# A change to a kernel

A Trainium2 kernel in raw Bass. Each change is traced through the code before it is run; then its result is given, and at the end why.

## The inputs

From the reference program:

~~~python
D_MODEL = 1024
BATCH = 1
SEQ = 128
DEPTH = 2
DEC_BATCH = 1
DEC_SEQ = 256
PAST_LEN = 128
GRID_W = 64
EPS = 1e-6
MLA_HEADS = 16
Q_RANK = 384
KV_RANK = 128
NOPE_DIM = 64
ROPE_DIM = 32
V_DIM = 64
ROPE_THETA = 10000.0
Q_BLOCK = 128
SSD_HEADS = 16
SSD_HEAD_DIM = 64
SSD_INNER = SSD_HEADS * SSD_HEAD_DIM
SSD_GROUPS = 2
SSD_STATE = 128
SSD_CONV_W = 5
SSD_CHUNK = 128
SSD_XBC = SSD_INNER + 2 * SSD_GROUPS * SSD_STATE
CONV_CH = 1024
CONV_W = 31
PEER_HEADS = 8
PEER_DQ = 256
N_KEYS = 128
N_EXPERTS = N_KEYS * N_KEYS
PEER_TOPK = 16
PEER_BLOCK = 128
N_BRANCH = 3
OFF_CQ = 0
OFF_CKV = OFF_CQ + Q_RANK
OFF_KR = OFF_CKV + KV_RANK
OFF_Z = OFF_KR + ROPE_DIM
OFF_XBC = OFF_Z + SSD_INNER
OFF_DT = OFF_XBC + SSD_XBC
OFF_GLU = OFF_DT + 2 * SSD_HEADS
N_IN = OFF_GLU + 2 * CONV_CH
kernel_name = "hybrid_mla_ssd_conv_peer_diffusion_step"
~~~

The reference program's inputs, by name, type and shape:

~~~text
x_prompt: float32 [1, 128, 1024]
x_sample: float32 [1, 256, 1024]
c: float32 [1, 1024]
cache_ckv: float32 [1, 2, 128, 128]
cache_krope: float32 [1, 2, 128, 32]
state_ssd_fwd: float32 [1, 2, 16, 64, 128]
state_ssd_bwd: float32 [1, 2, 16, 64, 128]
c_ctx: float32 [1024]
w_mod: float32 [2, 1024, 6144]
b_mod: float32 [2, 6144]
g_norm1: float32 [2, 1024]
g_norm2: float32 [2, 1024]
w_in: float32 [2, 1024, 5184]
w_gate: float32 [2, 1024, 3072]
b_gate: float32 [2, 3072]
g_q_norm: float32 [2, 384]
w_uq: float32 [2, 384, 1536]
g_kv_norm: float32 [2, 128]
w_ukv: float32 [2, 128, 2048]
w_attn_out: float32 [2, 1024, 1024]
ssd_conv_w: float32 [2, 5, 1536]
ssd_conv_b: float32 [2, 1536]
ssd_dt_bias: float32 [2, 2, 16]
ssd_a_log: float32 [2, 2, 16]
ssd_d: float32 [2, 16]
g_ssd_norm: float32 [2, 1024]
w_ssd_out: float32 [2, 1024, 1024]
cv_dw_w: float32 [2, 31, 1024]
cv_dw_b: float32 [2, 1024]
cv_ln_g: float32 [2, 1024]
cv_ln_b: float32 [2, 1024]
w_cv_pw2: float32 [2, 1024, 1024]
w_out: float32 [2, 1024, 1024]
w_peer_q: float32 [2, 1024, 2048]
peer_keys: float32 [2, 2, 128, 128]
peer_u: float32 [2, 16384, 1024]
peer_v: float32 [2, 16384, 1024]
g_final: float32 [1024]
~~~

## The kernel

This version passes the check below. Parts that the changes do not touch are left out, as marked.

~~~python
import math
from contextlib import ExitStack
import numpy as np
import concourse.bass as bass
from concourse import mybir
ALU = mybir.AluOpType
ACT = mybir.ActivationFunctionType
AX = mybir.AxisListType
F32 = mybir.dt.float32
U32 = mybir.dt.uint32
P = 128
D = 1024
KD = D // P
DEPTH = 2
T = 3
TOK = T * P
EPS = 1e-6
# ... lines 18 to 26 left out
SLOTS = PH * TOPK
NEG = -3.0e38
XIN, XOUT = 2 + P + 2 + 2 * P + 2, P + 2 + 2 * P
UIN, UOUT = 15 + P + 15 + 2 * P + 15, P + 15 + 2 * P
RING = 3
CHUNK = KD * 512
# ... lines 33 to 35 left out
V_GQ, V_CW, V_CB, V_UW, V_UB, V_LG, V_LB, V_GS, V_BG = 0, 3, 63, 75, 323, 331, 339, 347, 355
# ... lines 37 to 45 left out
        self.names, self.by, self.banks, self.before = [], [], [], []
# ... lines 47 to 74 left out
FIRST = 4
# ... lines 76 to 121 left out
    t, d, _ = u
# ... lines 123 to 177 left out
    for step, h in attention_order():
# ... lines 179 to 195 left out
    for step, u in ssd_order():
# ... lines 197 to 201 left out
        elif step not in ("AB0", "AB1"):
# ... lines 203 to 216 left out
    for step, i in front_order():
# ... lines 218 to 236 left out
    for step, t, i in expert_order():
# ... lines 238 to 251 left out
BATCH = 4
NB = SLOTS // BATCH
# ... lines 254 to 286 left out
    at = {}
# ... lines 288 to 319 left out
def expert_order():
    m = 0
    for t in range(T):
# ... lines 323 to 331 left out
        def due(b):
            if t == 0 and b < FIRST_TODO:
                return own * b / (FIRST_TODO - 1)
            if t == 0:
                return own + (total - own) * (b + 1 - FIRST_TODO) / (NB - 2 - FIRST_TODO)
            return total * (b + 1) / (NB - 4)
        for b in range(NB):
            yield "DOTS", t, b
            us = tuple(u for u in range(len(quads)) if first[u] // BATCH == b + 1)
            if us:
                yield "SPREAD", t, us
            for _ in range(QUERIES[b] if t == 0 and b < len(QUERIES) else 0):
                yield "PQ", None, QUERY_ORDER[m]
                m += 1
# ... lines 346 to 357 stand in the diff
        if step == "PQ":
            held.append((step, t, i))
            continue
        yield step, t, i
        if step == "SUM":
# ... lines 363 to 366 left out
class Sems:
    def __init__(self, nc, names):
        self.all = {n: nc.alloc_semaphore(n) for n in names}
    def __getitem__(self, name):
        return self.all[name]
    def span(self):
        ids = [s.num for s in self.all.values()]
        assert max(ids) - min(ids) + 1 == len(ids)
        return range(min(ids), max(ids) + 1)
class Steps:
    def __init__(self, sem):
        self.sem, self.n = sem, 0
    def __call__(self, ins):
        ins.then_inc(self.sem, 1)
        self.n += 1
        return self.n
class Kernel:
    def __init__(self, nc, io):
        self.nc, self.io = nc, io
# ... lines 386 to 389 left out
        self.hT = nc.alloc_sbuf_tensor("hT", [P, KD, TOK], F32)
        self.hn = nc.alloc_sbuf_tensor("hn", [P, T, D], F32)
        self.vec = nc.alloc_sbuf_tensor("vec", [P, N_VEC], F32)
        self.row = nc.alloc_sbuf_tensor("row", [P, N_ROW], F32)
        self.st = nc.alloc_sbuf_tensor("st", [P, 64], F32)
        self.pool_n = 30300
        self.ring0 = RING * CHUNK
        self.arena = nc.alloc_sbuf_tensor("arena", [P, self.ring0 + self.pool_n], F32)
        self.ps = [nc.alloc_psum_tensor(f"bank{b}", [P, 512], F32) for b in range(BANKS)]
        self.cT = self.st[:, 40:40 + 2 * KD].rearrange("p (k c) -> p k c", k=KD)
        self.ident = self.C[:, C_ID:C_ID + P]
        self.ones = self.C[:, C_ONE:C_ONE + P]
        self.tri = [self.C[:, C_TF:C_TF + P], self.C[:, C_TB:C_TB + P]]
        self.eps = self.C[:, C_EPS:C_EPS + 1]
        self.one = self.C[:, C_EPS + 1:C_EPS + 2]
        gather = [f"rows_landed{s}" for s in range(ROWS)]
# ... lines 406 to 411 stand in the diff
    def at(self, off, *shape):
        n = int(np.prod(shape))
        assert off + n <= self.pool_n, (off, shape)
        v = self.arena[:, self.ring0 + off:self.ring0 + off + n]
        if len(shape) == 2:
            v = v.rearrange("p (a b) -> p a b", a=shape[0])
        if len(shape) == 3:
            v = v.rearrange("p (a b c) -> p a b c", a=shape[0], b=shape[1])
        return v
    def late_rows(self):
        return [self.at(self.pool_n - 1536 + 512 * i, 512)[0:2, :] for i in range(3)]
    def h2(self, t):
        return self.at(25600, D) if t == 0 else self.hn[:, t, :]
    def place(self, chunk):
        n = self.chunks.index(chunk)
        beside = n == self.extra or (self.layer and n == RING)
        return (RING if beside else self.turn(n) % RING) * CHUNK
# ... lines 429 to 433 left out
    def load_weights(self, sp, l, upto):
        io = self.io
        while self.loaded < min(upto, len(self.chunks)):
# ... lines 437 to 445 left out
            src, width = {
                "big": (io["w_big"], CHUNK), "again": (io["w_big"], CHUNK), "small": (io["w_small"], KD * 64),
                "uq": (io["w_uq"], KQ * 512), "ukv": (io["w_ukv"], 2048)}[kind]
            s = self.place(self.chunks[n])
            src = src[bass.ds(l, 1), i].rearrange("a p n -> p (a n)")
            sp.dma_start(self.arena[:, s:s + width], src).then_inc(self.S[f"weights_landed{r % RING}"], 16)
            self.loaded += 1
    def load_extra(self, sp, l):
        s = self.place(self.chunks[self.extra])
        src = self.io["w_big"][bass.ds(l, 1), self.chunks[self.extra][1]].rearrange("a p n -> p (a n)")
        sp.dma_start(self.arena[:, s:s + CHUNK], src).then_inc(self.S["extra_weights_landed"], 16)
    def load_ahead(self, sp, l):
        for n in range(AHEAD):
            assert self.chunks[n] == ("big", W_MOD + n)
            src = self.io["w_big"][bass.ds(l, 1), W_MOD + n].rearrange("a p n -> p (a n)")
            sp.dma_start(self.arena[:, n * CHUNK:(n + 1) * CHUNK], src).then_inc(self.ahead[n], 16)
# ... lines 462 to 486 left out
        ins.then_inc(self.S["psum_full"], 1)
    def took(self, ins, name):
        by, n = self.G.taken(name)
        self.takes[by] += 1
# ... lines 491 to 508 stand in the diff
    K.dve_steps = steps
    with nc.Block() as block:
        @block.sync
        def _(sp):
            if l:
                K.loaded = AHEAD
            else:
                sp.dma_start(K.cT.rearrange("p a b -> p (a b)"), io["c_rows"]).then_inc(S["c_landed"], 16)
                K.load_weights(sp, l, 1)
# ... lines 518 to 525 stand in the diff
            K.load_weights(sp, l, FIRST + 3)
        @block.scalar
        def _(act):
            if l == 0:
                act.wait_ge(S["c_landed"], 16)
# ... lines 531 to 537 stand in the diff
                K.wait_full(act, name)
                for k in range(4):
                    ins = nc.scalar.activation(K.hT[:, k, t * P:(t + 1) * P], K.bank(name)[:, k * P:(k + 1) * P], ACT.Identity,
                                               scale=mcol[:, KD + k, min(t, 1):min(t, 1) + 1], bias=mcol[:, k, min(t, 1):min(t, 1) + 1])
                K.took(ins, name)
        @block.tensor
        def _(pe):
            if l == 0:
                pe.wait_ge(S["silu_c"], 1)
            for what, i in first_norm_order():
                if what == "mod":
                    modulation_pe(K, pe, i)
                else:
                    t, c = i
                    pe.wait_ge(K.consts, 16)
                    pe.wait_ge(S["h_ready"], t + 1)
                    K.wait_bank(pe, ("n1", t, c))
                    for k in range(4):
                        f = (4 * c + k) * P
                        mm = nc.tensor.transpose(K.bank(("n1", t, c))[:, k * P:(k + 1) * P], K.hn[:, t, f:f + P], K.ident)
                    K.full(mm)
            pe.wait_ge(S["mod_scaled"], 2)
            K.wait_bank(pe, ("modT", 0))
            for j in range(2 * KD):
                mm = nc.tensor.transpose(K.bank(("modT", 0))[:, 2 * j:2 * j + 2], rows[0:2, j * P:(j + 1) * P],
                                         K.C[0:2, C_ID:C_ID + 2])
            K.full(mm)
        @block.vector
# ... lines 566 to 575 stand in the diff
                for j in range(4):
                    ins = nc.vector.tensor_copy(r[:, j * P:(j + 1) * P], K.bank(("mod", n))[32 * j:32 * j + 2, 0:P])
                K.took(ins, ("mod", n))
                K.wait_taken(dve, ("mod", n))
                k = steps(nc.vector.tensor_tensor(r, r, brow[0:2, n * 512:(n + 1) * 512], ALU.add))
                dve.wait_ge(S["dve_step"], k)
                if n >= 2:
                    nc.vector.scalar_tensor_tensor(out=r, in0=r, scalar=1.0, in1=grow[0:2, (n - 2) * 512:(n - 1) * 512],
                                                   op0=ALU.add, op1=ALU.mult).then_inc(S["mod_scaled"], 1)
            K.wait_full(dve, ("modT", 0))
            K.took(nc.vector.tensor_copy(mcol.rearrange("p a b -> p (a b)"), K.bank(("modT", 0))[:, 0:4 * KD]), ("modT", 0))
            K.wait_taken(dve, ("modT", 0))
            for t in range(T):
                name = ("n1", t, 1)
                K.wait_full(dve, name)
                for k in range(4):
                    ins = nc.vector.tensor_scalar(K.hT[:, 4 + k, t * P:(t + 1) * P], K.bank(name)[:, k * P:(k + 1) * P],
                                                  mcol[:, KD + 4 + k, min(t, 1):min(t, 1) + 1],
                                                  mcol[:, 4 + k, min(t, 1):min(t, 1) + 1], ALU.mult, ALU.add)
                K.took(ins, name)
# ... lines 596 to 604 left out
class LateModulation:
    def __init__(self, K, r, bias, gain):
        self.K, self.r, self.bias, self.gain = K, r, bias, gain
# ... lines 608 to 610 left out
    def load_bias(self, sp, l, n):
        K = self.K
        if n > FIRST:
            sp.wait_ge(K.S["mod_done"], n - FIRST)
        rows = K.io["mod_rows"]
        sp.dma_start(self.bias, rows[bass.ds(l, 1), n * 512:(n + 1) * 512].to_broadcast([2, 512])).then_inc(K.S["bias_landed"], 16)
        if self.scales(n):
            g = 7 * D + (n - 8) * 512
            sp.dma_start(self.gain, rows[bass.ds(l, 1), g:g + 512].to_broadcast([2, 512])).then_inc(K.S["bias_landed"], 16)
    def store(self, sp, n):
        K = self.K
        sp.wait_ge(K.S["mod_done"], n - FIRST + 1)
        sp.dma_start(K.io["mod_scratch"][:, n * 512:(n + 1) * 512], self.r).then_inc(K.S["mod_stored"], 16)
    def take(self, act, n):
        K = self.K
        K.wait_full(act, ("mod", n))
        if n > FIRST:
            act.wait_ge(K.S["mod_stored"], 16 * (n - FIRST))
# ... lines 629 to 632 left out
    def finish(self, pool, n):
        K = self.K
        K.wait_taken(pool, ("mod", n))
        pool.wait_ge(K.S["bias_landed"], 16 * sum(1 + self.scales(i) for i in range(FIRST, n + 1)))
# ... lines 637 to 644 left out
    return bass.AP(tensor=t.tensor, offset=v * D, ap=[[0, P], [6 * D, 2], [1, D]])
def norm_act_stats(K, act, sq, which, before=0):
    nc, S = K.nc, K.S
    for t in range(T):
        if t:
            act.wait_ge(S["stats_sq"], 3 * before + t)
        nc.scalar.activation(sq, K.x[:, t, :], ACT.Square,
                             accum_out=K.st[:, 8 * which + t:8 * which + t + 1]).then_inc(S["stats_sq"], 1)
    act.wait_ge(S["stats_var"], before + 1)
    nc.scalar.activation(K.st[:, 8 * which + 3:8 * which + 6], K.st[:, 8 * which:8 * which + 3],
                         ACT.Sqrt).then_inc(S["stats_sqrt"], 1)
def norm_stats_dve(K, dve, which, before=0):
    nc, S = K.nc, K.S
    s = K.st[:, 8 * which:8 * which + 3]
    dve.wait_ge(S["stats_sq"], 3 * before + 3)
    nc.vector.tensor_scalar(s, s, 1.0 / D, EPS, ALU.mult, ALU.add).then_inc(S["stats_var"], 1)
    dve.wait_ge(S["stats_sqrt"], before + 1)
    r = K.st[:, 8 * which + 3:8 * which + 6]
    dve.wait_ge(S["dve_step"], K.dve_steps(nc.vector.reciprocal(r, r)))
def norm_apply_dve(K, dve, mrow, srow, tiles):
    nc, S = K.nc, K.S
    for t in tiles:
# ... lines 667 to 669 left out
        dve.wait_ge(S["dve_step"], n)
        nc.vector.tensor_tensor(K.h2(t), K.h2(t), srow[:, c, :], ALU.add).then_inc(S["h_ready"], 1)
# ... lines 672 to 686 left out
A_CQKV, A_KRDT, A_Z, A_XBC, A_UIN = 0, 1536, 1728, 4800, 9432
# ... lines 688 to 692 left out
def taps(K, dve, dst, src, wcol, bcol, width, length, m, done, ms):
    nc, S = K.nc, K.S
    before = {}
    for k in range(width):
        for j in ms:
            o, i = dst[j] if isinstance(dst, list) else dst[:, j, :], src[:, j % m, k:k + length]
            w = K.vec[:, wcol + width * j + k:wcol + width * j + k + 1]
            if k:
                dve.wait_ge(S["dve_step"], before[j])
# ... lines 702 to 712 left out
def conv_rows(K):
    rows = K.at(A_UIN, KD, UIN)
    return [rows[:, (k - 2) % KD, 0:UOUT] for k in range(KD)]
def long_convolution(K, dve):
    uin, first = K.at(A_UIN, KD, UIN), K.at(A_CONV, 2, UOUT)
    rows = [first[:, 0, :], first[:, 1, :]] + conv_rows(K)[2:]
# ... lines 719 to 724 left out
def rope(K, dve, src, dst, scratch, heads, t, done=None):
    nc, S, steps = K.nc, K.S, K.dve_steps
# ... lines 727 to 735 left out
    dve.wait_ge(S["dve_step"], n)
    n = steps(nc.vector.tensor_tensor(dst, src, cc, ALU.mult))
    dve.wait_ge(S["dve_step"], n)
# ... lines 739 to 745 left out
def project_in(K, l):
    nc, S, io = K.nc, K.S, K.io
# ... lines 748 to 753 left out
    steps = K.dve_steps
    st = K.st
    with nc.Block() as block:
        @block.sync
        def _(sp):
            K.load_weights(sp, l, K.chunks.index(("big", W_Z + 1)) + 4)
        @block.gpsimd
        def _(pool):
            for a, b in ((0, 2), (2 + P, 4 + P), (XIN - 2, XIN)):
                nc.gpsimd.memset(xin[:, :, a:b], 0.0)
            for a, b in ((0, 15), (15 + P, 30 + P), (UIN - 15, UIN)):
                last = nc.gpsimd.memset(uin[:, :, a:b], 0.0)
            last.then_inc(S["pads"], 1)
        @block.tensor
        def _(pe):
            def by_tokens(name, chunk, width, t):
                w = K.weights(chunk, KD, width)
                K.wait_bank(pe, name)
                for k in range(KD):
                    mm = nc.tensor.matmul(K.bank(name)[:, 0:width], K.hT[:, k, t * P:(t + 1) * P], w[:, k, :],
                                          start=k == 0, stop=k == KD - 1)
                K.full(mm)
            def by_features(name, chunk, m):
                w = K.weights(chunk, KD, 512)
                K.wait_weights(pe, chunk)
                K.wait_bank(pe, name)
                for k in range(KD):
                    mm = nc.tensor.matmul(K.bank(name)[:, 0:TOK], w[:, k, m * P:(m + 1) * P], K.hT[:, k, :],
                                          start=k == 0, stop=k == KD - 1)
                K.full(mm)
            for m in range(KD):
                by_features(("gt", m), ("big", W_GLU + 2 * (m // 4)), m % 4)
                by_features(("a", m), ("big", W_GLU + 2 * (m // 4) + 1), m % 4)
            K.wait_weights(pe, ("big", W_CQKV))
            for t in range(T):
                by_tokens(("cqkv", t), ("big", W_CQKV), 512, t)
            K.wait_weights(pe, ("small", 0))
            for t in range(T):
                by_tokens(("krdt", t), ("small", 0), 64, t)
            for m in range(XC):
                by_features(("xbc", m), ("big", W_XBC + m // 4), m % 4)
            for h in range(2):
                K.wait_weights(pe, ("big", W_Z + h))
                for t in range(T):
                    by_tokens(("z", h, t), ("big", W_Z + h), 512, t)
        @block.scalar
        def _(act):
# ... lines 801 to 808 left out
            for t in range(T):
                K.wait_taken(act, ("cqkv", t))
                nc.scalar.activation(squares[:, t, 0:Q_RANK], cqkv[:, t, 0:Q_RANK], ACT.Square,
                                     accum_out=st[:, 16 + t:17 + t])
                nc.scalar.activation(squares[:, t, Q_RANK:512], cqkv[:, t, Q_RANK:512], ACT.Square,
                                     accum_out=st[:, 19 + t:20 + t]).then_inc(S["sq_ready"], 1)
# ... lines 815 to 818 left out
            nc.scalar.activation(st[:, 16:22], st[:, 16:22], ACT.Sqrt).then_inc(S["ln_std"], 1)
            act.wait_ge(S["pads"], 1)
            def silu(m):
                act.wait_ge(S["x_conv_done"], m + 1)
                nc.scalar.activation(xbc[:, m, :], xbc[:, m, :], ACT.Silu,
                                     bias=K.vec[:, V_CB + m:V_CB + m + 1]).then_inc(S["x_silu"], 1)
# ... lines 825 to 841 left out
        def _(dve):
# ... lines 843 to 863 left out
            nc.vector.tensor_scalar(st[:, 19:22], st[:, 19:22], 1.0 / KV_RANK, EPS, ALU.mult, ALU.add).then_inc(S["lat_var"], 1)
            convolve(CONV_SCALE)
            dve.wait_ge(S["ln_std"], 1)
            dve.wait_ge(S["dve_step"], steps(nc.vector.reciprocal(st[:, 16:22], st[:, 16:22])))
# ... lines 868 to 888 left out
def attention(K, l):
    nc, S, io = K.nc, K.S, K.io
# ... lines 891 to 905 left out
    steps = K.dve_steps
    st = K.st
    SC = QK ** -0.5
    late = LateModulation(K, *[K.hn[0:2, 0, 512 * i:512 * (i + 1)] for i in range(2)], K.hn[0:2, 1, 0:512])
    with nc.Block() as block:
        @block.gpsimd
        def _(pool):
            for n in LATE_ATTENTION:
                late.finish(pool, n)
        @block.sync
        def _(sp):
            late.load_bias(sp, l, LATE_ATTENTION[0])
            sp.dma_start(ckvT[:, P:2 * P], io["cache_kvT"][bass.ds(l, 1)].rearrange("a p n -> p (a n)")).then_inc(S["ctx_loads"], 16)
            sp.dma_start(krT[NOPE:QK, P:2 * P], io["cache_krT"][bass.ds(l, 1)].rearrange("a p n -> p (a n)")).then_inc(S["ctx_loads"], 16)
            K.wait_taken(sp, ("krdt", T - 1))
            sp.dma_start(io["new_krope"][bass.ds(l, 1)].rearrange("a p n -> p (a n)"), krdt[:, 0, 0:ROPE]).then_inc(S["stores"], 16)
            sp.wait_ge(S["kv_ready"], 3)
            sp.dma_start(io["new_ckv"][bass.ds(l, 1)].rearrange("a p n -> p (a n)"), cqkv[:, 0, Q_RANK:512]).then_inc(S["stores"], 16)
            for n in LATE_ATTENTION:
                K.load_weights(sp, l, K.chunks.index(("big", W_MOD + n)) + 4)
                late.store(sp, n)
                if n < LATE_ATTENTION[-1]:
                    late.load_bias(sp, l, n + 1)
            K.load_weights(sp, l, K.chunks.index(("ukv", 0)) + 4)
            sp.wait_ge(S["stores"], 32)
        @block.scalar
        def _(act):
# ... lines 933 to 950 left out
            for step, h in attention_order():
# ... lines 952 to 956 left out
                if step == "SB":
# ... lines 958 to 961 left out
                    for name, a, z, j in pieces:
                        d = 0 if name == "SA" else 512
                        ins = nc.scalar.activation(pr[:, h % 2, d + a:d + z], K.bank((name, h))[:, a:z], ACT.Exp,
                                                   bias=mx[:, h % 2, j:j + 1], scale=SC,
                                                   accum_out=sm[:, h % 2, j:j + 1])
# ... lines 967 to 1122 left out
def ssd(K, l):
    nc, S, io = K.nc, K.S, K.io
# ... lines 1125 to 1143 left out
    steps = K.dve_steps
# ... lines 1145 to 1154 left out
    with nc.Block() as block:
# ... lines 1156 to 1192 left out
        def _(sp):
            def modulation(n):
                if n < LATE_SSD[-2]:
                    K.load_weights(sp, l, K.chunks.index(("big", W_MOD + max(n + 1, LATE_SSD[2]))) + 1)
                late.store(sp, n)
                late.load_bias(sp, l, n + 1)
                if n >= LATE_SSD[-2]:
                    K.load_weights(sp, l, K.chunks.index(("big", W_MOD + n + 1)) + 1)
            late.load_bias(sp, l, LATE_SSD[0])
            sp.dma_start(H, io["h0T"][bass.ds(l, 1)].rearrange("a p n -> p (a n)").rearrange("p (d n) -> p d n", d=2)).then_inc(S["ctx_loads"], 16)
            modulation(LATE_SSD[0])
            for step, u in ssd_order():
                if step == "MOD":
                    modulation(u)
                if step == "CS" and u[0] == 0:
                    K.wait_taken(sp, ("CS", u))
                    dst = io["new_state"][bass.ds(l, 1), u[1]].rearrange("a p n -> p (a n)")[:, u[2] * 512:(u[2] + 1) * 512]
                    sp.dma_start(dst, outs[:, u[2], :]).then_inc(S["stores"], 16)
            sp.wait_ge(S["stores"], 32 + 64)
# ... lines 1212 to 1337 left out
        def _(dve):
# ... lines 1339 to 1341 left out
            dve.wait_ge(S["dve_step"], n)
            nc.vector.scalar_tensor_tensor(out=ab, in0=raw, scalar=-1.0, in1=raw, op0=ALU.mult, op1=ALU.max).then_inc(S["dt_abs"], 1)
            n = steps(nc.vector.tensor_scalar(dt, raw, 0.0, None, ALU.max))
            dve.wait_ge(S["dve_step"], n)
            dve.wait_ge(S["dt_ln"], 1)
            n = steps(nc.vector.tensor_tensor(dt, dt, ab, ALU.add))
            dve.wait_ge(S["dve_step"], n)
# ... lines 1349 to 1371 left out
            for step, u in ssd_order():
# ... lines 1373 to 1386 left out
                if step == "YD":
                    dve.wait_ge(S["skip_ready"], t + 1)
                    if (t, g) in y_last:
                        dve.wait_ge(S["dve_step"], y_last[(t, g)])
# ... lines 1391 to 1398 left out
                if step == "CS":
                    K.wait_full(dve, name)
                    if t == 0:
                        if n_out >= 2:
                            dve.wait_ge(S["stores"], 32 + 32)
                        K.took(nc.vector.tensor_copy(outs[:, g, :], b[:, :]), name)
                        n_out += 1
                    else:
# ... lines 1407 to 1411 left out
                        dve.wait_ge(S["dve_step"], n)
# ... lines 1413 to 1423 left out
def branches(K, l):
    nc, S, io = K.nc, K.S, K.io
# ... lines 1426 to 1442 left out
    steps = K.dve_steps
    st = K.st
    srcs = [oT, yT, uT]
    late = LateModulation(K, *K.late_rows())
    with nc.Block() as block:
        @block.gpsimd
        def _(pool):
            for t in range(T):
                nc.gpsimd.tensor_tensor(y[:, t, :], y[:, t, :], z[:, t, :], ALU.mult).then_inc(S["y_ready"], 1)
            for n in LATE_BRANCHES:
                late.finish(pool, n)
        @block.sync
        def _(sp):
            for n in LATE_BRANCHES:
                K.load_weights(sp, l, K.chunks.index(("big", W_MOD + n)) + 4)
                late.store(sp, n)
            K.load_weights(sp, l, K.chunks.index(("big", W_BR + 4)) + 1)
            sp.wait_ge(S["y_ready"], 3)
            K.wait_taken(sp, ("br", 0, 0, 3))
            K.load_extra(sp, l)
            K.load_weights(sp, l, K.chunks.index(("big", W_BR + 11)) + 1)
            sp.wait_ge(S["mod_stored"], 16 * (12 - FIRST))
            K.wait_full(sp, ("yT", KD - 1))
            sp.wait_ge(S["uT_ready"], 1)
            for v, dst in zip((4, 3), norm2_rows(K)):
                sp.dma_start(dst, spread(io, v)).then_inc(S["norm_rows"], 16)
            K.wait_full(sp, ("br", 1, 1, 3))
            sp.dma_start(gate_rows(K), spread(io, 2)).then_inc(S["loads3"], 16)
            K.load_weights(sp, l, K.chunks.index(("big", W_PQ)) + 1)
        @block.scalar
        def _(act):
            for t in range(T):
                act.wait_ge(S["y_ready"], t + 1)
                act.wait_ge(S["stats_sq"], 3 + t)
                nc.scalar.activation(sqt, y[:, t, :], ACT.Square, accum_out=st[:, 24 + t:25 + t]).then_inc(S["stats_sq"], 1)
            for n in LATE_BRANCHES:
                late.take(act, n)
            for i, (br, h, m) in enumerate(BRANCH_ORDER):
                if i == 2:
                    act.wait_ge(S["stats_var"], 2)
                    nc.scalar.activation(st[:, 27:30], st[:, 24:27], ACT.Sqrt).then_inc(S["stats_sqrt"], 1)
                for k in range(KD) if (br, h, m) == (1, 0, 0) else ():
                    K.wait_full(act, ("yT", k))
                    K.took(nc.scalar.activation(yT[:, k, :], K.bank(("yT", k))[:, 0:TOK], ACT.Copy,
                                                scale=K.vec[:, V_GS + k:V_GS + k + 1]), ("yT", k))
# ... lines 1488 to 1491 left out
                if i < 4:
                    K.wait_taken(act, name)
                    nc.scalar.activation(gs[:, i % 2, :], early[:, m, :], ACT.Sigmoid, bias=K.vec[:, c:c + 1]).then_inc(S["early_open"], 1)
                else:
                    K.wait_full(act, name)
                    K.took(nc.scalar.activation(gs[:, i % 2, :], K.bank(name)[:, 0:TOK], ACT.Sigmoid,
                                                bias=K.vec[:, c:c + 1]), name)
                if LN_AFTER.get((br, h, m)) == "mu":
# ... lines 1500 to 1502 left out
                    for k in range(KD):
                        nc.scalar.activation(squ[:, k, :], uc[k], ACT.Square).then_inc(S["squares"], 1)
                if LN_AFTER.get((br, h, m)) == "var":
# ... lines 1506 to 1508 left out
                    for k in range(KD):
                        for a, e, b0 in ((0, P, 0), (P + 15, UOUT, P)):
                            ins = nc.scalar.activation(uT[:, k, b0:b0 + e - a], uc[k][:, a:e], ACT.Silu,
                                                       scale=K.vec[:, V_LG + k:V_LG + k + 1], bias=K.vec[:, V_LB + k:V_LB + k + 1])
                    ins.then_inc(S["uT_ready"], 1)
        @block.tensor
        def _(pe):
            for n in LATE_BRANCHES:
                modulation_pe(K, pe, n)
            for br, h, m in BRANCH_ORDER:
                for k in range(KD) if (br, h, m) == (1, 0, 0) else ():
                    pe.wait_ge(S["yn_ready"], 3)
                    K.wait_bank(pe, ("yT", k))
                    for t in range(T):
                        mm = nc.tensor.transpose(K.bank(("yT", k))[:, t * P:(t + 1) * P], y[:, t, k * P:(k + 1) * P], K.ident)
                    K.full(mm)
                for what, name, src in (("g", ("gate", br, h, m), K.hT), ("o", ("br", br, h, m), srcs[br])):
                    if what == "g" and (br, h) == (0, 0):
                        continue
                    if what == "o" and h == 0 and m == 0:
                        if br == 0:
                            K.wait_taken(pe, ("PV", HEADS - 2))
                        if br == 1:
                            K.wait_taken(pe, ("yT", KD - 1))
                        if br == 2:
                            pe.wait_ge(S["uT_ready"], 1)
                    branch_pe(K, pe, name, W_BR + 4 * br + 2 * h + (what == "o"), src)
                if (br, h, m) in LN_AFTER:
                    name = (LN_AFTER[br, h, m], 0)
                    K.wait_bank(pe, name)
                    parts = sums[:2] if name[0] == "mu" else sums[2:]
                    pe.wait_ge(S["part_sums"], 2 if name[0] == "mu" else 3)
                    for part in parts:
                        mm = nc.tensor.matmul(K.bank(name)[:, 0:UOUT], K.ones, part, start=part is parts[0], stop=part is parts[-1])
                    K.full(mm)
        @block.vector
        def _(dve):
            for i, (br, h, m) in enumerate(BRANCH_ORDER):
                if i == 1:
                    dve.wait_ge(S["stats_sq"], 6)
                    nc.vector.tensor_scalar(st[:, 24:27], st[:, 24:27], 1.0 / D, EPS, ALU.mult, ALU.add).then_inc(S["stats_var"], 1)
                if i == 4:
                    dve.wait_ge(S["stats_sqrt"], 2)
                    dve.wait_ge(S["dve_step"], steps(nc.vector.reciprocal(st[:, 27:30], st[:, 27:30])))
                    for t in range(T):
                        nc.vector.tensor_scalar(y[:, t, :], y[:, t, :], st[:, 27 + t:28 + t], None, ALU.mult).then_inc(S["yn_ready"], 1)
# ... lines 1555 to 1581 left out
                if (br, h, m) in LN_AFTER:
# ... lines 1583 to 1588 left out
                    else:
                        dve.wait_ge(S["dve_step"], steps(nc.vector.reciprocal(std, std)))
# ... lines 1591 to 1598 left out
B_ROUTE = CHUNK
def experts(K, l):
    nc, S, io = K.nc, K.S, K.io
# ... lines 1602 to 1609 left out
    part_space = [[K.at(K.pool_n - 2 * D, D), K.hn[:, 0, :]]] + [[K.at(o + 9216, D), K.at(o + 10240, D)]] * 2
# ... lines 1611 to 1634 left out
    st = K.st
# ... lines 1636 to 1638 left out
        a = K.place(("big", W_PQ + k // 2 - 1)) + k % 2 * 2 * D
        return K.arena[:, a:a + 2 * D]
    for n in range(T * SLOTS - BATCH, T * SLOTS) if l + 1 < DEPTH else ():
        assert ROW_OF[n] in spare or K.place(("big", W_PQ + ROW_OF[n] // 2 - 1)) >= AHEAD * CHUNK
    def landed(eng, t, n):
# ... lines 1644 to 1649 stand in the diff
        def _(sp):
            sp.dma_start(keys, io["keysT"][bass.ds(l, 1)].rearrange("a p n -> p (a n)").rearrange("p (d n) -> p d n", d=2)).then_inc(S["key_loads"], 16)
            K.load_weights(sp, l, len(K.chunks))
# ... lines 1653 to 1660 stand in the diff
            nc.gpsimd.memset(masks, 0.0).then_inc(S["masks"], 1)
            pool.wait_ge(S["masks"], 2)
            for g in range(4):
                nc.gpsimd.memset(masks[32 * g:32 * g + 32, g:g + 1], 1.0).then_inc(S["masks"], 1)
            K.wait_taken(pool, ("out", *OUT_LATER[-1]))
            pool.wait_ge(S["x_added"], 3)
            for t in range(T):
                for n in range(SLOTS):
# ... lines 1669 to 1683 left out
                    if old is not None:
                        pool.wait_ge(S["v_done"], old // BATCH + 1)
                    nc.gpsimd.indirect_dma_start(row(k), None, io["experts"],
                                                 bass.IndirectOffsetOnAxis(ap=ei[:, t % 2, column(t, n):column(t, n) + 1], axis=0))\
                        .then_inc(K.gathered[k], 16)
        @block.scalar
        def _(act):
# ... lines 1691 to 1700 left out
            def deviation(t):
                act.wait_ge(S["stats_sq"], 6 + t)
                nc.scalar.activation(K.h2(t), K.x[:, t, :], ACT.Square, accum_out=st[:, 32 + t:33 + t]).then_inc(S["stats_sq"], 1)
                act.wait_ge(S["stats_sq"], 7 + t)
                nc.scalar.activation(st[:, 35 + t:36 + t], st[:, 32 + t:33 + t], ACT.Sqrt, scale=1.0 / D, bias=K.eps)\
                    .then_inc(S["stats_sqrt"], 1)
# ... lines 1707 to 1710 left out
            def take_spread(t, us):
                before = sum(len(spreads(x)[0]) for x in range(t))
                for c in range(2):
                    for u in us:
                        if c == 0 and before + u == 0:
                            act.wait_ge(S["h_ready"], T + 1)
                        if c == 0 and before + u == 4:
                            act.wait_ge(S["h_ready"], 2 * T)
# ... lines 1719 to 1744 left out
            for step, t, i in gelu_first():
                b = i
                if step == "PQ":
                    K.wait_full(act, ("pq", i))
                    if i == 0:
                        act.wait_ge(S["v_done"], last_batch(ROW_E, 1) + 1)
# ... lines 1751 to 1756 stand in the diff
                    if t > 1:
                        act.wait_ge(S["x_out"], t - 1)
                    take_scores(t, i)
                if step == "SPREAD":
                    take_spread(t, i)
                if step == "SUM":
                    j = t * NB + b
# ... lines 1764 to 1767 left out
        @block.tensor
        def _(pe):
# ... lines 1770 to 1777 left out
            def queries(c, js):
                wt = K.weights(("big", W_PQ + c), KD, 512)
                for j in js:
                    for k in range(KD):
                        mm = nc.tensor.matmul(K.bank(("pq0", c))[:, j * P:(j + 1) * P], wt[:, k, j * P:(j + 1) * P],
                                              K.hT[:, k, 0:P], start=k == 0, stop=k == KD - 1)
# ... lines 1784 to 1805 left out
            def spread_out(t, us):
                quads = [spreads(t)[0][u] for u in us]
                assert len({a for _, a in quads}) == len(us)
                for c in range(2):
                    for u in us:
                        K.wait_bank(pe, ("spread", t, u, c))
                    for g in range(4):
                        for u, (r, a) in zip(us, quads):
                            rows, tok = slice(32 * a, 32 * a + 32), 32 * a + 4 * r + g
# ... lines 1815 to 1822 left out
            pe.wait_ge(S["h_ready"], T + 1)
# ... lines 1824 to 1854 left out
            for t in (1, 2):
                pe.wait_ge(S["h_ready"], T + t + 1)
                norm2_pe(K, pe, t)
            for step, t, i in expert_order():
# ... lines 1859 to 1877 left out
                if step == "SUM":
# ... lines 1879 to 1893 left out
                    mm.then_inc(S["v_done"], 1)
        @block.vector
        def _(dve):
# ... lines 1897 to 1907 left out
            def added_later(i):
# ... lines 1909 to 1911 left out
                dve.wait_ge(S["dve_step"], k)
                xv = K.x[:, t, h * 512:(h + 1) * 512]
                nc.vector.tensor_tensor(xv, xv, sent[:, i, :], ALU.add).then_inc(S["x_added"], 1)
            def inverse(t):
                dve.wait_ge(S["stats_sqrt"], 3 + t)
                r = st[:, 35 + t:36 + t]
                nc.vector.reciprocal(r, r).then_inc(S["rstd_ready"], 1)
                dve.wait_ge(S["rstd_ready"], 1 + t)
            def top16(src, vals, idx, ms):
                for m in ms:
                    k = steps(nc.vector.max(out=vals[:, m, 0:8], in_=src[:, m - ms[0], :]))
                dve.wait_ge(S["dve_step"], k)
# ... lines 1924 to 1926 left out
                dve.wait_ge(S["dve_step"], k)
# ... lines 1928 to 1931 left out
                dve.wait_ge(S["dve_step"], k)
# ... lines 1933 to 1935 left out
                dve.wait_ge(S["dve_step"], k)
# ... lines 1937 to 1939 left out
                dve.wait_ge(S["dve_step"], k)
            def chosen(hot, places, ids, out, heads):
# ... lines 1942 to 1947 left out
                dve.wait_ge(S["dve_step"], k)
# ... lines 1949 to 1951 left out
                dve.wait_ge(S["dve_step"], k)
                dve.wait_ge(S["dve_step"], steps(nc.vector.tensor_reduce(out[:, a:a + n], some, AX.X, ALU.add)))
            def route(t, parts):
                for part in parts:
# ... lines 1956 to 1968 left out
                    dve.wait_ge(S["dve_step"], steps(nc.vector.tensor_copy(f1[:, ms, :], x1[:, ms, :])))
# ... lines 1970 to 1978 left out
                    dve.wait_ge(S["dve_step"], k)
# ... lines 1980 to 1987 left out
                    dve.wait_ge(S["dve_step"], k)
                    steps(nc.vector.tensor_copy(hf[:, a:e], hi[:, a:e]))
                    k = steps(nc.vector.tensor_copy(lf[:, a:e], lo[:, a:e]))
                    dve.wait_ge(S["dve_step"], k)
# ... lines 1992 to 1996 left out
                    dve.wait_ge(S["dve_step"], k)
                    k = steps(nc.vector.tensor_scalar(e1[:, a:e], e1[:, a:e], K.row[:, R_BASE:R_BASE + 1], None, ALU.add))
                    dve.wait_ge(S["dve_step"], k)
                    yield
            def gates(t, part):
# ... lines 2002 to 2005 left out
                dve.wait_ge(S["dve_step"], k)
                k = steps(nc.vector.reciprocal(sm[:, hs], sm[:, hs]))
                dve.wait_ge(S["dve_step"], k)
                nc.vector.tensor_tensor(ex[:, hs, :], ex[:, hs, :], sm[:, hs].unsqueeze(2).to_broadcast([P, n, TOPK]),
                                        ALU.mult).then_inc(S["perm_in"], 1)
            def permuted(t, part):
# ... lines 2012 to 2021 left out
                dve.wait_ge(S["dve_step"], k)
                dve.sem_inc(S["routed"], 1)
                dst = gpm[:, t % 2, n:n + w, :].rearrange("p (r q a) m -> p r q a m", r=8, a=4)
                for r in range(8):
                    for q in range(e - a):
                        ins = nc.vector.tensor_tensor(dst[:, r, q], src[1][:, r, q].unsqueeze(2).to_broadcast([P, 4, 4]),
                                                      masks.unsqueeze(1).to_broadcast([P, 4, 4]), ALU.mult)
# ... lines 2029 to 2032 left out
            dve.wait_ge(S["loads3"], 16)
# ... lines 2034 to 2049 left out
            for step, t, i in expert_order():
# ... lines 2051 to 2053 left out
                    gates(t, i)
                    pieces = None
                if step == "PIECE":
                    if pieces is None:
                        pieces = route(t, (1,) if t == 0 else (0, 1))
# ... lines 2059 to 2064 stand in the diff
                        j = t * NB + i
                        u = spread_of(t)[n]
                        n_use = sum(len(spreads(x)[0]) for x in range(t)) + u
                        landed(dve, t, n)
# ... lines 2069 to 2072 left out
                        nc.vector.tensor_tensor_reduce(out=U_rows, in0=U_rows, in1=spread_h[:, SPREAD_PLACES[spread_places()[n_use][0]], :], scale=1.0, scalar=0.0,
                                                       op0=ALU.mult, op1=ALU.add, accum_out=dots[:, j % 2, a:a + 1]).then_inc(S["dot_done"], 1)
                if step == "SUM":
                    j = t * NB + i
                    dve.wait_ge(S["gelu_done"], j + 1)
                    if j >= 2:
                        dve.wait_ge(S["v_done"], j - 1)
# ... lines 2080 to 2083 left out
                    for a, z in zip(cuts, cuts[1:]):
                        ins = nc.vector.tensor_tensor(
                            Z[:, j % 2, a:z, 28:32], gel[:, j % 2, a:z].unsqueeze(2).to_broadcast([P, z - a, 4]),
# ... lines 2087 to 2090 left out
                if step == "OUT":
                    dve.wait_ge(S["gate_loads"], 16)
                    dve.wait_ge(S["v_done"], (t + 1) * NB)
# ... lines 2094 to 2100 left out
                    dve.wait_ge(S["dve_step"], k)
                    dve.wait_ge(S["acc_taken"], t + 1)
                    nc.vector.tensor_tensor(K.x[:, t, :], K.x[:, t, :], tmp, ALU.add).then_inc(S["x_out"], 1)
                    dve.wait_ge(S["x_out"], t + 1)
# ... lines 2105 to 2114 left out
def trunk_kernel(nc, io):
    K = Kernel(nc, io)
    S = K.S
    for l in range(DEPTH):
        K.layer, K.loaded, K.pe_at, K.takes = l, 0, 0, {"act": 0, "dve": 0, "norm": 0}
        modulate_and_norm(K, l)
        project_in(K, l)
        attention(K, l)
        ssd(K, l)
# ... lines 2124 to 2155 stand in the diff
    a = {k: np.ascontiguousarray(v) for k, v in a.items()}
    L = DEPTH
    def big(w, cols):
        w = w[:, :, cols]
        n = w.shape[2] // 512
        return w.reshape(L, KD, P, n, 512).transpose(0, 3, 2, 1, 4).reshape(L, n, P, CHUNK)
# ... lines 2162 to 2185 left out
    rows = np.concatenate([a["g_kv_norm"], a["ssd_dt_bias"].reshape(L, 32), a["ssd_a_log"].reshape(L, 32), a["ssd_d"], base], axis=1)
# ... lines 2187 to 2202 left out
    consts[:, C_EPS] = EPS
# ... lines 2204 to 2219 left out
    io = {}
    for name in arrays:
        arrays[name] = np.ascontiguousarray(arrays[name])
        io[name] = nc.dram_tensor(f"in_{name}_dram", arrays[name].shape, F32, kind="ExternalInput").ap()
    for name, shape in outs.items():
        io[name] = nc.dram_tensor(f"out_{name}_dram", shape, F32, kind="ExternalOutput").ap()
    io["mod_scratch"] = nc.dram_tensor("mod_scratch", (2, 6 * D), F32, kind="Internal").ap()
# ... lines 2227 to 2232 left out
~~~

## The check

Each version is built for the chip and then run in the instruction-level simulator with its race detector on. The run must end, and the outputs must be finite and agree with the reference within bounds. A version can fail by a data race, a semaphore race, a deadlock, NaN or inf, wrong values, a read of memory that it has not written, or a refusal by the build. The simulator fills memory that was never written with NaN and refuses most reads of bytes that still belong to an earlier tile. The race detector takes semaphore waits and drains, with what follows from them, as order. Queue order serves between TensorE's matmuls and transposes, except in the row-tile case below; on another engine it does not order a compute instruction's write after an earlier compute instruction's read, whatever the distance. It also counts as data races, when nothing orders them, two engines on one PSUM bank and 32-partition quadrant, reads included; two matmuls from different row tiles of one tiling mode into one bank and quadrant; and two Pool instructions in which different Q7 cores both read or both write the same 16 partitions, the cores being counted from each operand's start partition. A wait on an engine's compute instruction covers its earlier compute instructions. Most reads of SBUF or PSUM bytes last written under another tensor's name are refused, padding included.

## Change 1, to the kernel above

~~~diff
--- before.py
+++ after.py
@@ -346,12 +346,15 @@
             if b == NB - 1 and t < T - 1:
                 yield "SPREAD", t + 1, (0, 1)
             yield "SUM", t, b
+            if b == 2 and t > 0:
+                yield "STATS", t - 1, None
             if b == NB - 1 and t < T - 1:
                 yield "SPREAD", t + 1, (2, 3)
             while done < total and done < due(b):
                 yield todo[done]
                 done += 1
         yield "OUT", t, None
+    yield "STATS", T - 1, None
 def gelu_first():
     held = []
     for step, t, i in expert_order():
@@ -406,6 +409,8 @@
         self.ahead = [nc.alloc_semaphore(f"ahead_landed{n}") for n in range(AHEAD)]
         self.start = nc.alloc_semaphore("start_landed")
         self.consts = nc.alloc_semaphore("consts_landed")
+        self.next_rows = nc.alloc_semaphore("next_rows_landed")
+        self.flat_hT = self.hT[:, :, :].rearrange("p k n -> p (k n)")
         self.gathered = [nc.alloc_semaphore(n) for n in gather]
         self.S = Sems(nc, NAMES + [f"weights_landed{i}" for i in range(RING)] + [f"sums_landed{i}" for i in range(SUMS)])
         self.sums = nc.dram_tensor("sums_scratch", (2, 96, P), F32, kind="Internal").ap()
@@ -491,18 +496,22 @@
         assert self.takes[by] == n, (name, self.takes[by], n)
         ins.then_inc(self.S[by + "_took"], 1)
 NAMES = ["perm_in", "masks","psum_full", "act_took", "dve_took", "norm_took", "dve_step", "act_step", "pool_step", "loads", "loads2",
-         "loads3", "stores", "mod_scaled", "mod_stored", "stats_sq", "stats_var", "stats_sqrt", "h_ready",
+         "loads3", "stores", "mod_scaled", "mod_stored", "stats_sq", "early_sq", "early_root", "early_rstd", "final_ready", "final_gain", "y_stored", "stats_var", "stats_sqrt", "h_ready",
          "x_conv_done", "x_silu", "u_conv_done", "cq_ready", "kv_ready", "kr_ready", "q_roped", "rope_rows",
          "max_ready", "dt_abs", "dt_ln", "cum_ready", "exps_ready", "exp_seg", "m_ready", "xdt_ready", "xw_ready",
          "y_ready", "yn_ready", "uc_ready", "sq_ready", "ln_std", "ln_ready", "uT_ready", "merged", "x_added",
          "soft_in", "soft_exp", "x_out", "routed", "dot_done", "gelu_done", "z_ready", "v_done", "spread_ready", "acc_taken", "pads",
          "ctx_loads", "c_landed", "silu_c", "skip_ready", "extra_weights_landed", "norm_rows", "gate_loads", "early_open", "rstd_ready", "mod_done",
          "bias_landed", "mod_biased", "lat_var", "dta_ready", "key_loads", "sums_inverse", "weights_normal", "part_sums", "sums_stored", "decays_in", "gates_ready", "squares"]
+def load_first_rows(K, sp, l, brow, grow, landed):
+    rows = K.io["mod_rows"]
+    sp.dma_start(brow[0:2, :], rows[bass.ds(l, 1), 0:FIRST * 512].to_broadcast([2, FIRST * 512])).then_inc(landed, 16)
+    sp.dma_start(grow[0:2, :], rows[bass.ds(l, 1), 6 * D:7 * D].to_broadcast([2, D])).then_inc(landed, 16)
 def modulate_and_norm(K, l):
     nc, S, io = K.nc, K.S, K.io
     rows = K.at(CHUNK, FIRST * 512)
-    brow = K.at(CHUNK + 2048, FIRST * 512)
-    grow = K.at(CHUNK + 4096, D)
+    brow = K.flat_hT[:, 0:FIRST * 512] if l else K.at(CHUNK + 2048, FIRST * 512)
+    grow = K.flat_hT[:, FIRST * 512:FIRST * 512 + D] if l else K.at(CHUNK + 4096, D)
     sq = K.at(CHUNK + 5120, D)
     mcol = K.at(CHUNK + 6144, 2 * KD, 2)
     steps = Steps(S["dve_step"])
@@ -518,8 +527,8 @@
                 sp.dma_start(K.x[:, :, :], io["x"].rearrange("(t p) n -> p t n", p=P)).then_inc(K.start, 16)
                 sp.dma_start(K.C[:, :], io["consts"]).then_inc(K.consts, 16)
                 K.load_weights(sp, l, 2)
-            sp.dma_start(brow[0:2, :], io["mod_rows"][bass.ds(l, 1), 0:FIRST * 512].to_broadcast([2, FIRST * 512])).then_inc(S["loads"], 16)
-            sp.dma_start(grow[0:2, :], io["mod_rows"][bass.ds(l, 1), 6 * D:7 * D].to_broadcast([2, D])).then_inc(S["loads"], 16)
+            if l == 0:
+                load_first_rows(K, sp, l, brow, grow, S["loads"])
             K.load_weights(sp, l, FIRST)
             sp.dma_start(K.vec[:, :], io["vecs"][bass.ds(l, 1)].rearrange("a p n -> p (a n)")).then_inc(S["loads2"], 16)
             sp.dma_start(K.row[:, :], io["rows"][bass.ds(l, 1), :].to_broadcast([P, N_ROW])).then_inc(S["loads2"], 16)
@@ -531,7 +540,15 @@
                 nc.scalar.activation(K.cT, K.cT, ACT.Silu).then_inc(S["silu_c"], 1)
             act.wait_ge(K.start, 16)
             act.wait_ge(K.consts, 16)
-            norm_act_stats(K, act, sq, 0)
+            if l == 0:
+                norm_act_stats(K, act, sq, 0)
+            else:
+                act.wait_ge(S["stats_var"], 1)
+                nc.scalar.activation(K.st[:, 3:6], K.st[:, 0:3], ACT.Sqrt).then_inc(S["stats_sqrt"], 1)
+                act.sem_inc(S["stats_sq"], T)
+                act.wait_ge(S["early_rstd"], 1)
+                for t in range(T):
+                    nc.scalar.activation(K.hn[:, t, :], K.x[:, t, :], ACT.Copy, scale=K.st[:, 3 + t:4 + t]).then_inc(S["h_ready"], 1)
             K.wait_taken(act, ("modT", 0))
             for t in range(T):
                 name = ("n1", t, 0)
@@ -566,10 +583,16 @@
         def _(dve):
             dve.wait_ge(K.start, 16)
             dve.wait_ge(K.consts, 16)
-            norm_stats_dve(K, dve, 0)
-            for t in range(T):
-                nc.vector.tensor_scalar(K.hn[:, t, :], K.x[:, t, :], K.st[:, 3 + t:4 + t], None, ALU.mult).then_inc(S["h_ready"], 1)
-            dve.wait_ge(S["loads"], 32)
+            if l == 0:
+                norm_stats_dve(K, dve, 0)
+                for t in range(T):
+                    nc.vector.tensor_scalar(K.hn[:, t, :], K.x[:, t, :], K.st[:, 3 + t:4 + t], None, ALU.mult).then_inc(S["h_ready"], 1)
+                dve.wait_ge(S["loads"], 32)
+            else:
+                nc.vector.tensor_scalar(K.st[:, 0:3], K.st[:, 0:3], 1.0 / D, EPS, ALU.mult, ALU.add).then_inc(S["stats_var"], 1)
+                dve.wait_ge(S["stats_sqrt"], 1)
+                nc.vector.reciprocal(K.st[:, 3:6], K.st[:, 3:6]).then_inc(S["early_rstd"], 1)
+                dve.wait_ge(K.next_rows, 32)
             for n in range(FIRST):
                 r = rows[0:2, n * 512:(n + 1) * 512]
                 K.wait_full(dve, ("mod", n))
@@ -1644,6 +1667,8 @@
         own = t * SLOTS + n
         k = ROW_OF[own]
         eng.wait_ge(K.gathered[k], 16 * (l * ROW_OF.count(k) + ROW_OF[:own + 1].count(k)))
+    final_gain = K.flat_hT[:, 0:D]
+    final_rows = [K.flat_hT[:, D:2 * D], K.flat_hT[:, 2 * D:3 * D], K.hn[:, 1, :]]
     steps = K.dve_steps
     with nc.Block() as block:
         @block.sync
@@ -1653,8 +1678,17 @@
             sp.wait_ge(S["v_done"], G_BATCHES)
             sp.dma_start(g2, spread(io, 5)).then_inc(S["gate_loads"], 16)
             if l + 1 < DEPTH:
+                sp.wait_ge(S["v_done"], 2 * NB)
+                load_first_rows(K, sp, l + 1, K.flat_hT[:, 0:FIRST * 512], K.flat_hT[:, FIRST * 512:FIRST * 512 + D], K.next_rows)
                 sp.wait_ge(S["v_done"], T * NB - 1)
                 K.load_ahead(sp, l + 1)
+            else:
+                sp.wait_ge(S["v_done"], NB)
+                sp.dma_start(final_gain, io["g_final"].to_broadcast([P, D])).then_inc(S["final_gain"], 16)
+                for t in range(T):
+                    sp.wait_ge(S["final_ready"], t + 1)
+                    sp.dma_start(io["y"][t * P:(t + 1) * P, :], final_rows[t]).then_inc(S["y_stored"], 16)
+                sp.wait_ge(S["y_stored"], 16 * T)
         @block.gpsimd
         def _(pool):
             nc.gpsimd.memset(Z.rearrange("p a b c -> p (a b c)"), 0.0).then_inc(S["masks"], 1)
@@ -1751,6 +1785,17 @@
                     K.took(nc.scalar.copy(qT1[:, i, :], K.bank(("pq", i))[:, 0:2 * P]), ("pq", i))
                 if step == "GATES":
                     soft(t, i)
+                if step == "STATS":
+                    if t == T - 1:
+                        nc.scalar.activation(st[:, 62:63], K.one, ACT.Sqrt)
+                    act.wait_ge(S["x_out"], t + 1)
+                    if t:
+                        act.wait_ge(S["early_sq"], t)
+                    nc.scalar.activation(K.hn[:, 0, :], K.x[:, t, :], ACT.Square, accum_out=st[:, t:t + 1]).then_inc(S["early_sq"], 1)
+                    if l + 1 == DEPTH:
+                        act.wait_ge(S["early_sq"], t + 1)
+                        nc.scalar.activation(st[:, 3 + t:4 + t], st[:, t:t + 1], ACT.Sqrt, scale=1.0 / D, bias=K.eps)\
+                            .then_inc(S["early_root"], 1)
                 if step == "SCORES":
                     act.wait_ge(S["routed"], 1 + t)
                     act.wait_ge(S["v_done"], last_batch(ROW_S) + 1)
@@ -2059,6 +2104,13 @@
                     next(pieces, None)
                 if step == "PLACE":
                     permuted(t, i)
+                if step == "STATS" and l + 1 == DEPTH:
+                    dve.wait_ge(S["early_root"], t + 1)
+                    r = st[:, 3 + t:4 + t]
+                    dve.wait_ge(S["dve_step"], steps(nc.vector.reciprocal(r, r)))
+                    dve.wait_ge(S["final_gain"], 16)
+                    nc.vector.scalar_tensor_tensor(out=final_rows[t], in0=K.x[:, t, :], scalar=r, in1=final_gain,
+                                                   op0=ALU.mult, op1=ALU.mult).then_inc(S["final_ready"], 1)
                 if step == "DOTS":
                     for a in range(BATCH):
                         n = BATCH * i + a
@@ -2124,32 +2176,8 @@
         branches(K, l)
         experts(K, l)
         assert K.loaded == len(K.chunks) and K.pe_at == len(K.G.names)
-        nc.all_engine_barrier(sems_to_clear=S.span())
-    final_norm(K)
-def final_norm(K):
-    nc, S, io = K.nc, K.S, K.io
-    gf = K.at(0, D)
-    sq = K.at(D, D)
-    y = K.at(2 * D, T, D)
-    K.dve_steps = Steps(S["dve_step"])
-    with nc.Block() as block:
-        @block.sync
-        def _(sp):
-            sp.dma_start(gf, io["g_final"].to_broadcast([P, D])).then_inc(S["loads"], 16)
-            for t in range(T):
-                sp.wait_ge(S["h_ready"], t + 1)
-                sp.dma_start(io["y"][t * P:(t + 1) * P, :], y[:, t, :]).then_inc(S["stores"], 16)
-            sp.wait_ge(S["stores"], 16 * T)
-        @block.scalar
-        def _(act):
-            norm_act_stats(K, act, sq, 0)
-        @block.vector
-        def _(dve):
-            norm_stats_dve(K, dve, 0)
-            dve.wait_ge(S["loads"], 16)
-            for t in range(T):
-                nc.vector.scalar_tensor_tensor(out=y[:, t, :], in0=K.x[:, t, :], scalar=K.st[:, 3 + t:4 + t], in1=gf,
-                                               op0=ALU.mult, op1=ALU.mult).then_inc(S["h_ready"], 1)
+        if l + 1 < DEPTH:
+            nc.all_engine_barrier(sems_to_clear=S.span())
 def kernel(**a):
     import concourse.bacc as _bacc
     from concourse.bass_utils import run_bass_kernel_spmd as _run
~~~

### Trace

1. The hunks in order.
 - `expert_order` yields `("STATS", t-1, None)` after SUM b=2 for t=1,2, and `("STATS", 2, None)` at the end.
 - `Kernel` gains `next_rows` (outside `S`) and `flat_hT`, a view of `hT`.
 - `NAMES` gains seven semaphores: `early_sq`, `early_root`, `early_rstd`, `final_ready`, `final_gain`, `y_stored`, with the rest unchanged (six by count).
 - `load_first_rows` is new; layer 1's `brow`/`grow` move to `flat_hT`.
 - SP loads these rows in the first block only for l=0.
 - ACT in layer 1 takes the root, bumps `stats_sq` by 3 and writes `hn`.
 - DVE in layer 1 does variance and reciprocal only.
 - `experts` gets `final_gain`/`final_rows`, SP loads and y stores, ACT STATS and DVE STATS.
 - The last barrier and `final_norm` go.

2. Sizes. `hT` holds 8*384 = 3072 fp32 per partition. `brow` takes 0:2048 and `grow` 2048:3072, which ends exactly at the edge. `final_gain` 0:1024, rows 1024:2048 and 2048:3072 also fit; the third row is `hn[:, 1, :]`. No new SBUF is allocated. `next_rows` is allocated before `Sems`, so the contiguity assert in `span` is not disturbed by it.

3. Can the layer-0 load into `hT` overtake readers? SP waits `v_done` >= 2*NB. The printed matmul reader is `queries`, and PQ steps are yielded only when t == 0, before that tile's SUMs. PE completes matmuls in order, as the Trainium skill's TensorE page states, so 2*NB covers them. ACT's earlier writes of `hT` precede those reads. Any alias of `hT` in lines 1611 to 1634 is not printed. On the printed lines this closes.

4. Is `next_rows` counted right? Two DMAs of +16 give 32, and DVE waits 32, so no partial count can satisfy it. It is outside the cleared span and issued once, at l=0. The DMA may cross the barrier without harm, since nothing writes `hT` in layer 1 before the DVE wait and its chain.

5. Layer 1 overwrites `brow` and `grow` with the normalised `hT`. The last `brow` read, n=3, increments `dve_step` and is waited. The last `grow` read increments `mod_scaled` to 2. PE waits 2, transposes into `modT`, and DVE waits full. ACT waits `modT` taken by DVE. Both writers of `hT` therefore follow both readers. Operands start at partition 0 with `r`, so quadrants agree.

6. Layer 1 statistics. ACT wrote `st[:, 0:3]` as three sums in layer 0, before the barrier. DVE scales in place and raises `stats_var` to 1. ACT takes Sqrt to `st[:, 3:6]` and raises `stats_sqrt` to 1. DVE waits 1, inverts and raises `early_rstd`; ACT waits that before `scale=K.st[:, 3 + t:4 + t]`. A [P,1] scale with Copy is legal for ScalarE. The stale-scalar hazard is closed by the semaphore.

7. Do later counts still hold? `stats_sq` formerly ended this block at 3. `act.sem_inc(S["stats_sq"], T)` gives 3, and `branches` waits 3+t with t=0 first. `stats_var` 2 and `stats_sqrt` 2 in `branches` still mean the second event. `h_ready` ends at 3 from ACT, and PE's t+1 waits order its transposes of `hn`. `steps` counts its own calls, so the missing reciprocal step shifts nothing.

8. ACT STATS scratch in `hn[:, 0, :]`. `part_space` names that memory for tile 0. At t=1, b=2 ACT waits `x_out` >= 1, which DVE raises after reading its tile 0 parts. For t=1,2 the parts lie in `K.at`. The next two Squares wait `early_sq` 1 and 2, ordering the repeated writes. `late` in attention used `hn` earlier, in another block. Gather rows placed there would be in unseen lines. Closed as printed.

9. Could STATS deadlock? ACT at (t=1,b=2) needs `x_out` 1. DVE's OUT 0 comes before tile 1's DOTS and needs `v_done` NB and `acc_taken` 1; of ACT's work, PE's NB batches need only what ACT has already issued. The line raising `acc_taken` is left out. DVE's own STATS 0 in layer 1 waits `early_root` 1, after its SUM 2, and ACT reaches STATS with gelu of b=2 behind it, whose dots are issued. The order is the same generator on both; `gelu_first` holds PQ, which is tile 0 only. For t=2 last, OUT 2 precedes STATS 2 on both. SP's printed waits in `experts` before `final_gain` are on `v_done` only, raised by PE. No cycle appears.

10. Layer 1 output. DVE writes `final_rows[0]` after its OUT wait of `v_done` >= NB, past all PQ reads. `final_gain` is loaded after `v_done` >= NB and waited at 16. ACT computes sqrt(sum/D + eps) after waiting `early_sq` t+1, then DVE inverts with a `dve_step` wait before using `r`. The formula equals the removed one. `final_rows[2]` overwrites h2(1) only after tile 2's OUT, when `v_done` is 3*NB; tile 1's spreads feed batches finished then.

11. Stores. SP waits `final_ready` 1, 2, 3, each row has its own buffer, and the final wait is 48. With three DMAs outstanding on `y_stored`, only the full total is tested, so no partial wait is ambiguous. `final_gain` has one DMA.

12. `st[:, 62:63]` receives a dummy Sqrt of `K.one`. `cT` covers 40:56 and no printed reader touches 62; it is written once per layer with the barrier between. `st[:, 0:6]` in `experts` meets no other printed use, the others being 24:30 and 32:38.

13. Removed pieces. `final_norm` took the old `loads`, `stores` and `h_ready` waits with it; all have replacements. The barrier after layer 0 remains, with clear. `x` is not written after its tile's OUT in `experts`, so ACT's and DVE's late reads are safe. The unconditional parts of the PE loop on a STATS step are partly unseen; its printed tests are by step name.

14. Forecast. The riskiest new access is the reuse of `hT` for rows and final outputs; `sp.wait_ge(S["v_done"], 2 * NB)`, the NB wait and the `mod_scaled` chain close it. Counts, values and order come out consistent. The remaining doubt lies in unseen aliases and columns. A pass is expected.

Verdict before the run: it passes the check (chance of passing: 83 in 100).

### Result

The version passed the check. It also gave the right result on a Trainium2 chip.

## Why change 1 passed

A near version deadlocked:

~~~text
DeadlockException: Deadlock detected!
simulate(): machine quiescent with 17 timeline(s) still parked — deadlock:
  Core 0: ACT waits for an instruction of its own.
  Core 0: ACT is stuck at I-16736 (Activation, kernel.py:1499): stats_sq (Sem136) is 0 and must be >= 3. ACT I-16736 (Activation, kernel.py:1499) would add 1, but ACT is stuck at it; 5 more instructions would add to it.
  Core 0: DVE is stuck at I-17397 (TensorTensor, kernel.py:1594): early_open (Sem189) is 0 and must be >= 1. ACT I-16750 (Activation, kernel.py:1516) would add 1, but comes 11 instructions after I-16736, where ACT is stuck; 3 more instructions would add to it.
[cut]
~~~

From that version to this one:

~~~diff
--- before.py
+++ after.py
@@ -497,5 +497,5 @@
         ins.then_inc(self.S[by + "_took"], 1)
 NAMES = ["perm_in", "masks","psum_full", "act_took", "dve_took", "norm_took", "dve_step", "act_step", "pool_step", "loads", "loads2",
-         "loads3", "stores", "mod_scaled", "mod_stored", "stats_sq", "early_sq", "early_root", "final_ready", "final_gain", "y_stored", "stats_var", "stats_sqrt", "h_ready",
+         "loads3", "stores", "mod_scaled", "mod_stored", "stats_sq", "early_sq", "early_root", "early_rstd", "final_ready", "final_gain", "y_stored", "stats_var", "stats_sqrt", "h_ready",
          "x_conv_done", "x_silu", "u_conv_done", "cq_ready", "kv_ready", "kr_ready", "q_roped", "rope_rows",
          "max_ready", "dt_abs", "dt_ln", "cum_ready", "exps_ready", "exp_seg", "m_ready", "xdt_ready", "xw_ready",
@@ -546,5 +546,6 @@
                 act.wait_ge(S["stats_var"], 1)
                 nc.scalar.activation(K.st[:, 3:6], K.st[:, 0:3], ACT.Sqrt).then_inc(S["stats_sqrt"], 1)
-                act.wait_ge(S["rstd_ready"], 1)
+                act.sem_inc(S["stats_sq"], T)
+                act.wait_ge(S["early_rstd"], 1)
                 for t in range(T):
                     nc.scalar.activation(K.hn[:, t, :], K.x[:, t, :], ACT.Copy, scale=K.st[:, 3 + t:4 + t]).then_inc(S["h_ready"], 1)
@@ -591,5 +592,5 @@
                 nc.vector.tensor_scalar(K.st[:, 0:3], K.st[:, 0:3], 1.0 / D, EPS, ALU.mult, ALU.add).then_inc(S["stats_var"], 1)
                 dve.wait_ge(S["stats_sqrt"], 1)
-                nc.vector.reciprocal(K.st[:, 3:6], K.st[:, 3:6]).then_inc(S["rstd_ready"], 1)
+                nc.vector.reciprocal(K.st[:, 3:6], K.st[:, 3:6]).then_inc(S["early_rstd"], 1)
                 dve.wait_ge(K.next_rows, 32)
             for n in range(FIRST):
~~~

The easiest break was the count that a removed call used to leave behind. In layer 1 `norm_act_stats(K, act, sq, 0)` no longer runs, so its three increments of `stats_sq` are gone. In `branches` ACT still runs `act.wait_ge(S["stats_sq"], 3 + t)`, which asks for 3 at t=0.

The near version shows that: ACT I-16736 finds `stats_sq` at 0 and needs 3. Its own increment comes only after the wait, so ACT waits for itself, and DVE then parks on `early_open`.

`act.sem_inc(S["stats_sq"], T)` restores the 3. It signals no data: no layer 1 Square stands behind it. The barrier clears the `S` semaphores between layers, so layer 1 starts from 0.

The same diff replaces `rstd_ready` by `early_rstd`. `inverse` waits `dve.wait_ge(S["rstd_ready"], 1 + t)`, so an early increment could have met that wait before the reciprocal it guards. That second effect was not run, since the deadlock came first.

The deciding rule, that an absolute wait needs every increment it counts, comes from the code and the message.

The trace in hindsight. The forecast was right. Step 7 decided it: it counted the missing three increments and found the `act.sem_inc` that replaces them. It did not look at `rstd_ready`.

Step 1 says "gains seven semaphores"; six names are added, as its own list shows. Step 3 says PQ steps come "before that tile's SUMs"; they alternate with them, each batch's PQ before that batch's SUM only. The wait for 2*NB covers both readings. Step 12 lists the other printed `st` uses as 24:30 and 32:38; 24:30 is used in `branches`, not `experts`, and the printed 16:22 of `project_in` is missing. None of them meets 0:6.

Steps 3, 8, 9, 12 and 13 rested partly on left-out lines: aliases of `hT`, gather rows, the raise of `acc_taken`, the waits inside `load_weights`, and `st` columns. The pass settles these for the simulated schedule, and the chip run gave the right result.

To carry over. When a change drops a helper call in one layer, list every increment it made and check each later absolute wait on those semaphores. When an existing semaphore is borrowed for a new signal, check its later waits too.
